# A change to a kernel

A Trainium2 kernel in raw Bass. Each change is traced through the code before it is run; then its result is given, and at the end why.

## The inputs

From the reference program:

~~~python
D_MODEL = 1024
BATCH = 1
SEQ = 256
DEPTH = 1
DEC_BATCH = 8
DEC_SEQ = 4
PAST_LEN = 256
PAGE_SIZE = 128
HEAD_DIM = 64
MIX_WIDTH = D_MODEL
SB_WIDTH = MIX_WIDTH // 2
NSA_WIDTH = MIX_WIDTH - SB_WIDTH
H_SB = SB_WIDTH // HEAD_DIM
H_NSA = NSA_WIDTH // HEAD_DIM
KV_GROUPS = 2
HPG = H_NSA // KV_GROUPS
COMP_BLOCK = 32
COMP_STRIDE = 16
COMP_HID = 128
SEL_BLOCK = 64
TOP_N = 8
WINDOW = 512
Q_BLOCK = 128
PEER_HEADS = 8
N_KEYS = 128
N_EXPERTS = N_KEYS * N_KEYS
PEER_TOPK = 16
D_KEY = 256
TOK_CHUNK = 256
ALPHA = (2.0 * DEPTH) ** 0.25
BETA = (8.0 * DEPTH) ** -0.25
LN_EPS = 1e-5
NEG = -1e30
FORCE = 1e4
SCALE = HEAD_DIM ** -0.5
OFF_SBKV = SB_WIDTH
OFF_QB = 3 * SB_WIDTH
OFF_NSAKV = OFF_QB + NSA_WIDTH
OFF_WIN = OFF_NSAKV + 4 * KV_GROUPS * HEAD_DIM
OFF_GATE = OFF_WIN + 2 * KV_GROUPS * HEAD_DIM
IN_COLS = OFF_GATE + 3 * H_NSA
kernel_name = 'hybrid_stickbreak_nsa_peer_step'
_drawn_inputs = setup_inputs
def setup_inputs(seed: int = 0) -> dict:
    key = jax.random.key(seed)
    ks = jax.random.split(key, 20)
    nrm = lambda k, shape, scale: jax.random.normal(k, shape, jnp.float32) * scale
    n_pages = PAST_LEN // PAGE_SIZE
    n_used = DEC_BATCH * n_pages
    n_pool = n_used + max(1, n_used // 4)
    win_buf = min(WINDOW, PAST_LEN)
    page_table = jax.random.permutation(ks[0], n_pool)[:n_used].reshape(DEC_BATCH, n_pages).astype(jnp.int32)
    return {
        'x_prompt': nrm(ks[1], (BATCH, SEQ, D_MODEL), 1.0),
        'x_sample': nrm(ks[2], (DEC_BATCH, DEC_SEQ, D_MODEL), 1.0),
        'cache_sb_kv': nrm(ks[3], (DEPTH, n_pool, PAGE_SIZE, 2, H_SB, HEAD_DIM), 1.0),
        'cache_nsa_kv': nrm(ks[4], (DEPTH, n_pool, PAGE_SIZE, 4, KV_GROUPS, HEAD_DIM), 1.0),
        'cache_win_kv': nrm(ks[5], (DEPTH, DEC_BATCH, win_buf, 2, KV_GROUPS, HEAD_DIM), 1.0),
        'page_table': page_table,
        'w_in': nrm(ks[6], (DEPTH, D_MODEL, IN_COLS), D_MODEL ** -0.5),
        'cmp_pe': nrm(ks[7], (DEPTH, 2, COMP_BLOCK, HEAD_DIM), 0.1),
        'cmp_w1': nrm(ks[8], (DEPTH, 2, COMP_BLOCK, HEAD_DIM, COMP_HID), (COMP_BLOCK * HEAD_DIM) ** -0.5),
        'cmp_w2': nrm(ks[9], (DEPTH, 2, COMP_HID, HEAD_DIM), COMP_HID ** -0.5),
        'mix_norm_g': 1.0 + nrm(ks[10], (DEPTH, MIX_WIDTH), 0.02),
        'w_out': nrm(ks[11], (DEPTH, MIX_WIDTH, D_MODEL), BETA * MIX_WIDTH ** -0.5),
        'ln1_g': 1.0 + nrm(ks[12], (DEPTH, D_MODEL), 0.02),
        'ln1_b': nrm(ks[13], (DEPTH, D_MODEL), 0.02),
        'peer_w_q': nrm(ks[14], (DEPTH, D_MODEL, PEER_HEADS * D_KEY), D_MODEL ** -0.5),
        'peer_sub_keys': nrm(ks[15], (DEPTH, PEER_HEADS, 2, N_KEYS, D_KEY // 2), (D_KEY // 2) ** -0.5),
        'peer_u': nrm(ks[16], (DEPTH, N_EXPERTS, D_MODEL), D_MODEL ** -0.5),
        'peer_v': nrm(ks[17], (DEPTH, N_EXPERTS, D_MODEL), BETA),
        'ln2_g': 1.0 + nrm(ks[18], (DEPTH, D_MODEL), 0.02),
        'ln2_b': nrm(ks[19], (DEPTH, D_MODEL), 0.02),
    }
def setup_inputs(seed=0):
    import zlib
    import numpy as np
    out = dict(_drawn_inputs(seed))
    spreads = {}
    factors = {}
    for name, (base, spread) in spreads.items():
        noise = np.random.default_rng([zlib.crc32(name.encode()), seed]).standard_normal(out[name].shape)
        drawn = base * np.exp(spread * noise) if base else spread * noise
        out[name] = __import__('jax').numpy.asarray(drawn.astype(out[name].dtype))
    for name, factor in factors.items():
        out[name] = (out[name] * factor).astype(out[name].dtype)
    return out
~~~

## The kernel

This version passes the check below. Parts that the changes do not touch are left out, as marked.

~~~python
from contextlib import ExitStack
import numpy as np
import concourse.bass as bass
from concourse import mybir
F32 = mybir.dt.float32
F32R = mybir.dt.float32r
I32 = mybir.dt.int32
U32 = mybir.dt.uint32
ALU = mybir.AluOpType
ACT = mybir.ActivationFunctionType
AX = mybir.AxisListType.X
D = 1024
KD = D // 128
TP = 256
NB = 8
TS = 4
T = TP + NB * TS
TOK = [(0, 128), (128, 128), (256, 32)]
PAST = 256
PAGES = NB * 2
HD = 64
# ... lines 22 to 25 left out
NC_ = 15
NSEQ = 1 + NB
ZT = 23
KA, VA, QB, CK, SK, SV, WK, WV, GT = 4, 8, 12, 16, 18, 19, 20, 21, 22
NE = 128
# ... lines 31 to 35 left out
def constants():
# ... lines 37 to 50 left out
    bias = np.zeros((128, 8, 2, NC_))
# ... lines 52 to 77 left out
    cb, ct = (col % 64) // 8, col % 4
# ... lines 79 to 86 left out
    order, at, parts = {}, 0, []
# ... lines 88 to 95 left out
NLIVE = sum(CONST[n][1] for n in ("ident", "ones", "iota", "rowoff", "rowlen"))
def trunk(nc, xT, w_in, w_gate, w_out, w_q, keysT, uT, v, w1, pe_cmp, w2, vecs, cache_sb, cache_nsa,
# ... lines 98 to 100 left out
    with ctx:
# ... lines 102 to 104 left out
        def at(name, shape, where, dt=F32):
            return nc.alloc_sbuf_tensor_at(name, [shape[0]] + list(shape[1:]), dt, offset=base + 4 * where)
        def bump(words):
            placed[0] += (words + 15) // 16 * 16
            return placed[0] - (words + 15) // 16 * 16
# ... lines 110 to 113 left out
            return n
        at_con = bump(NCONST)
        con = at("con", [128, NCONST], at_con)
        vec = at("vec", [128, 5, KD], bump(5 * KD))
        pt = at("pt", [1, PAGES], bump(PAGES), I32)
        ring = at("ring", [128, 4, D], bump(4 * D))
        at_x = bump(KD * T)
        at_h = bump(KD * T)
        at_a = bump(NE * T)
        at_w1 = bump(4096)
        rest = bump(256)
# ... lines 125 to 133 left out
        at_e = o + PAGES * 512
        sqb = kvs[:, 0:KD, 512:512 + T]
        o += PAGES * 1024
# ... lines 137 to 159 stand in the diff
        o += 256
        wg = at("wg", [128, KD, 24], o)
# ... lines 162 to 164 left out
        grow = at("grow", [128, 2, 3], o)
        gtmp = at("gtmp", [128, 2, 24], o + 16)
# ... lines 167 to 173 stand in the diff
        zb = at("zb", [128, 768], at_cmp)
        lb = at("lb", [128, 768], at_cmp + 768)
        sp_ = at("sp_", [128, 768], at_cmp + 1536)
        ab = at("ab", [128, 768], at_cmp + 2304)
        wb = at("wb", [128, 768], at_cmp + 3072)
        ptc = at("ptc", [NC_, 8, TP], at_cmp)
        sc_ = at("sc_", [128, 16, NC_], at_cmp + 3840)
        ptns = at("ptns", [32, 2, 256], at_w1 + 3072)
        ptcs = at("ptcs", [NC_, 256], at_w1 + 3584)
        ssc = at("ssc", [128, 2, NC_], at_w1 + 3840)
# ... lines 184 to 188 left out
        h_hi = at("h_hi", [128, KD, T], at_h, F32R)
        h_lo = at("h_lo", [128, KD, T], at_con + NLIVE, F32R)
# ... lines 191 to 215 left out
        gates = at("gates", [128, NE, T], at_a)
        u_out = at("u_out", [128, 2, T], at_x)
        slotT = at("slotT", [128, 3, T], at_x + 2 * T)
# ... lines 219 to 227 stand in the diff
        ps = ctx.enter_context(nc.psum_tensor("ps", [128, 8, 512], F32))
        def k(name, rows=128):
            a, n = CONST[name]
            return con[0:rows, a:a + n]
        def sem(name):
            return ctx.enter_context(nc.semaphore(name))
        con_in, small_in, pt_in, cmp_in, nsk_in, win_in, keys_in = map(
            sem, ("con_in", "small_in", "pt_in", "cmp_in", "nsk_in", "win_in", "keys_in"))
        x_in = [sem(f"x_in{q}") for q in range(4)]
        kv_in = [sem(f"kv_in{q}") for q in range(4)]
        x_h, x_l, o_h, o_l = map(sem, ("x_h", "x_l", "o_h", "o_l"))
# ... lines 239 to 245 stand in the diff
            "ss_half", "ss_qk", "ss_ln", "ss_sp", "ss_tri", "ss_arg", "ss_w", "ss_pv", "ss_o"))
        nc_qk, nc_s, nc_e, nc_p, nc_t, nc_pt = map(sem, ("nc_qk", "nc_s", "nc_e", "nc_p", "nc_t", "nc_pt"))
        np_qk, np_s, np_e, np_p, np_t, np_pt, np_pv, np_o = map(sem, (
            "np_qk", "np_s", "np_e", "np_p", "np_t", "np_pt", "np_pv", "np_o"))
        ns_qk, ns_r, ns_t, ns_s, ns_e, ns_p, ns_tb, ns_pt, ns_pv, ns_o = map(sem, (
            "ns_qk", "ns_r", "ns_t", "ns_s", "ns_e", "ns_p", "ns_tb", "ns_pt", "ns_pv", "ns_o"))
        rm_sq, rm_mm, rm_sd, rm_on = map(sem, ("rm_sq", "rm_mm", "rm_sd", "rm_on"))
        m_pre = sem("m_pre")
        ln_mm, ln_c, ln_sq, ln_v, ln_sd, ln_g, ln_h = map(sem, (
            "ln_mm", "ln_c", "ln_sq", "ln_v", "ln_sd", "ln_g", "ln_h"))
        h_h, h_l, q_sb, s_mm, s_sb = map(sem, ("h_h", "h_l", "q_sb", "s_mm", "s_sb"))
        part_hi, part_lo, w_mm = map(sem, ("part_hi", "part_lo", "w_mm"))
        rt_exp_in, rt_exp, rt_pick, rt_t, rt_slot = map(sem, ("rt_exp_in", "rt_exp", "rt_pick", "rt_t", "rt_slot"))
        u_act, one_ready, g_mm, g_sb = map(sem, ("u_act", "one_ready", "g_mm", "g_sb"))
        spill = [sem(f"spill{r}") for r in range(2)]
        a_full = [sem(f"a_full{r}") for r in range(4)]
        y_mul, y_h, y_l = map(sem, ("y_mul", "y_h", "y_l"))
        dve_link, act_link = map(sem, ("dve_link", "act_link"))
        out_y, out_kv, out_win = map(sem, ("out_y", "out_kv", "out_win"))
        N_IN, N_OUT, N_Q = GT, KD, 16
        AT_OUT, AT_Q = N_IN, N_IN + N_OUT
        AT_U = AT_Q + N_Q
        AT_V = AT_U + NE
        def filled(n):
            return n % 4, 16 * (n // 4 + 1)
        U_ALONE = NE - T // 8
        def place(n):
            return n % 4 if n < AT_U + U_ALONE else 4 + n % 2
        block = ctx.enter_context(nc.Block())
        @block.sync
        def _(sp):
            def load(n, src):
                if n >= 4:
                    sp.wait_ge(part_lo, 2 * (n - 3))
                sp.dma_start(ring[:, n % 4, :], src).then_inc(full[n % 4], 16)
# ... lines 281 to 291 stand in the diff
                load(AT_Q + n, w_q[n])
            tile = lambda t, i, r: t[bass.ds(4 * i + r, 1)].rearrange("a p c -> (a p) c")
            def store(r, act_done, dst):
                sp.wait_ge(u_act, act_done)
                sp.dma_start(dst, u_out[:, r % 2, :]).then_inc(spill[r % 2], 16)
# ... lines 297 to 300 left out
            with sp.Fori(2, NE // 4) as i:
                for r in range(4):
                    sp.wait_ge(part_lo, 8 * i + 2 * (AT_U + r - 3))
                    sp.dma_start(ring[:, (AT_U + r) % 4, :], tile(uT, i, r)).then_inc(full[(AT_U + r) % 4], 16)
                    store(r, 4 * i + r - 1, tile(a_dram, i - 2 + r // 2, (r + 2) % 4))
# ... lines 306 to 317 stand in the diff
                    sp.dma_start(ring[:, (AT_V + r) % 4, :], tile(v, i, r)).then_inc(full[(AT_V + r) % 4], 16)
                    sp.wait_ge(y_l, 4 * i + r - 3)
                    sp.dma_start(a_in[:, r, :], tile(a_dram, i, r)).then_inc(a_full[r], 16)
            for c in range(0, KD, 2):
                sp.wait_ge(ln_h, c + 2)
                sp.dma_start(y_out[:, c:c + 2, :], sqb[:, c:c + 2, :]).then_inc(out_y, 16)
            sp.wait_ge(out_y, 16 * KD // 2)
            sp.wait_ge(out_kv, 32)
            sp.wait_ge(out_win, 48)
# ... lines 327 to 334 stand in the diff
            nc.gpsimd.memset(qbd_a[:, :, :, :], 0.0)
            nc.gpsimd.memset(qbd_b[:, :, :], 0.0).then_inc(zero_done, 1)
# ... lines 337 to 339 left out
            for n in range(PAGES):
                b, p = n // 2, n % 2
                pool.dma_start(cmpT[:, 2 + 2 * b:4 + 2 * b, :, 64 * p:64 * p + 64].rearrange("p g k n -> p (g k) n"),
                               src(cache_cmp, n).rearrange("a p g k n -> (a p) (g k) n")).then_inc(cmp_in, 16)
            pool.wait_ge(w_mm, 2 * N_IN)
# ... lines 345 to 350 left out
            pool.dma_start(kv_out[:, 0:8, :], zT[:, KA:KA + 8, :]).then_inc(out_kv, 16)
            pool.dma_start(kv_out[:, 8:14, :], zT[:, CK:CK + 6, :]).then_inc(out_kv, 16)
            pool.wait_ge(v_sb, 3)
# ... lines 354 to 357 left out
            pool.wait_ge(h_l, KD)
            pool.dma_start(keys[:, :, :], keysT).then_inc(keys_in, 16)
        @block.tensor
        def _(pe):
            mm = nc.tensor.matmul
            ident = k("ident")
            pe.sem_inc(g_mm, 2)
            def parts(slot, hi_, lo_, c, bank, start, stop):
                block_ = slice(c * 128, (c + 1) * 128)
                hi, lo = w_hi[slot][:, block_], w_lo[slot][:, block_]
# ... lines 368 to 375 stand in the diff
                    if kd % 4 == 3:
                        ins.then_inc(w_mm, 1)
                    between(kd)
# ... lines 379 to 393 stand in the diff
            ins.then_inc(gate_mm, 1)
            pe.wait_ge(con_in, 16)
            pe.wait_ge(z_sb, 4 + ZT)
            for tt, (t0, n) in enumerate(TOK):
                a, b = (4, 6, 0)[tt], (5, 7, 1)[tt]
                tok = slice(t0, t0 + n)
                for j in range(4):
                    nc.tensor.transpose(ps[0:n, a, j * 128:(j + 1) * 128], zT[:, VA + j, tok], ident)
                nc.tensor.transpose(ps[0:n, b, 0:128], zT[:, SV, tok], ident)
                nc.tensor.transpose(ps[0:n, b, 128:256], zT[:, WV, tok], ident)
# ... lines 404 to 438 stand in the diff
                hp, half = h // 2, slice((h % 2) * HD, (h % 2 + 1) * HD)
                b = 1 + h % 2
                mm(ps[:, b, 0:256], zT[half, KA + hp, 0:128], zT[half, hp, 0:256], start=True, stop=True)
                mm(ps[:, b, 256:384], zT[half, KA + hp, 128:256], zT[half, hp, 128:256],
                   start=True, stop=True).then_inc(sb_qk, 1)
            def sb_sums(h):
                pe.wait_ge(sb_sp, h + 1)
                if h >= 2:
                    pe.wait_ge(sb_arg, h - 1)
                b, x = 3 + h % 2, (h % 2) * 384
                mm(ps[:, b, 0:256], k("negtri"), sp_[:, x:x + 256], start=True, stop=False)
                mm(ps[:, b, 128:256], k("negones"), sp_[:, x + 256:x + 384], start=False, stop=False)
                mm(ps[:, b, 0:128], ident, k("block"), start=False, stop=True)
                mm(ps[:, b, 256:384], k("negtri"), sp_[:, x + 256:x + 384], start=True, stop=False)
                mm(ps[:, b, 256:384], ident, k("block"), start=False, stop=True).then_inc(sb_tri, 1)
            def sb_values(h):
# ... lines 455 to 460 left out
                mm(ps[half, b, 0:256], vnat[:, 0, hp, half], wb[:, x:x + 256], start=True, stop=False)
                mm(ps[half, b, 128:256], vnat[:, 1, hp, half], wb[:, x + 256:x + 384],
# ... lines 463 to 472 stand in the diff
                        c = p * 256 + hp * 64 + h * 8
                        ins = mm(ps[:, 0, c:c + 8], kvs[:, 2 * h + p, hp * 128:(hp + 1) * 128], qbd_a[:, hp, h, :],
# ... lines 475 to 503 left out
            pe.wait_ge(nsk_in, 16 * PAGES)
# ... lines 505 to 580 left out
            pe.wait_ge(ss_w, 1)
# ... lines 582 to 622 left out
            for w in range(2):
# ... lines 624 to 634 stand in the diff
                    ins = mm(ps[:, 0, 0:T], k("ones"), x[:, c, :], start=c == 0, stop=c == KD - 1)
                ins.then_inc(ln_mm, 1)
                for c in range(KD):
                    pe.wait_ge(ln_sq, KD * n + c + 1)
# ... lines 639 to 649 stand in the diff
                if tt:
# ... lines 651 to 673 left out
            with pe.Fori(0, T // 32) as i:
                for r in range(4):
                    def pair(kd):
# ... lines 677 to 686 left out
                        ins.then_inc(g_mm, 1)
# ... lines 688 to 690 left out
            pe.wait_ge(u_act, 4 + NE)
            def experts_down(r, lows, ready, start, stop):
                pe.wait_ge(y_l, ready)
                for c in range(KD):
                    if c % 4 == 0:
                        pe.wait_ge(part_lo, lows[c // 4])
                    ins = parts(4 + r % 2, y_hi[:, r % 2, :], y_lo[:, r % 2, :], c, c, start, stop)
                    if c % 4 == 3:
                        ins.then_inc(w_mm, 1)
# ... lines 700 to 708 left out
        def _(act):
            A = nc.scalar.activation
            done = [0]
            def link(ins):
                done[0] += 1
                ins.then_inc(act_link, 1)
                act.wait_ge(act_link, done[0])
            def high(ring_slot, arrived, slot, half=None, used=None):
                act.wait_ge(full[ring_slot], arrived)
                if used is not None:
                    act.wait_ge(w_mm, used)
                x = slice(0, D) if half is None else slice(half * D // 2, (half + 1) * D // 2)
                nc.scalar.copy(w_hi[slot][:, x], ring[:, ring_slot, x]).then_inc(part_hi, 2 if half is None else 1)
            def high_of(n, used=None):
                high(*filled(n), place(n), used=used)
            high_of(0)
            for c in range(KD):
                act.wait_ge(x_in[c // 2], 16)
                nc.scalar.copy(x_hi[:, c, :], xTs[:, c, :]).then_inc(x_h, 1)
# ... lines 728 to 730 left out
            with act.Fori(0, 4) as i:
                for r in range(4):
                    act.wait_ge(w_mm, 8 * i + 2 * (r + 1))
                    nc.scalar.copy(zT[:, bass.ds(4 * i + r, 1), :], ps[:, r:r + 1, 0:T]).then_inc(z_sb, 1)
                    high(r, 16 * i + 32, r)
            for c in range(16, N_IN):
                act.wait_ge(w_mm, 2 * (c + 1))
                nc.scalar.copy(zT[:, c, :], ps[:, c % 4, 0:T]).then_inc(z_sb, 1)
# ... lines 739 to 741 left out
            nc.scalar.copy(zT[0:24, GT, :], ps[0:24, 2, 0:T]).then_inc(z_sb, 1)
            for tt, (t0, n) in enumerate(TOK):
                a, b = (4, 6, 0)[tt], (5, 7, 1)[tt]
                act.wait_ge(v_mm, tt + 1)
                nc.scalar.copy(vnat[0:n, tt, 0:4, :], ps[0:n, a, :].rearrange("p (a b) -> p a b", b=128))
                nc.scalar.copy(vnat[0:n, tt, 4:6, :], ps[0:n, b, 0:256].rearrange("p (a b) -> p a b", b=128))
# ... lines 748 to 767 stand in the diff
                if h >= 2:
                    act.wait_ge(sb_arg, h - 1)
                nc.scalar.copy(zb[:, x], ps[:, 1 + h % 2, 0:384])
                ins = A(lb[:, x], ps[:, 1 + h % 2, 0:384], ACT.Abs)
                ins.then_inc(sb_zc, 1)
                act.wait_ge(sb_zc, h + 1)
                link(A(lb[:, x], lb[:, x], ACT.Exp, scale=-1.0))
                A(lb[:, x], lb[:, x], ACT.Ln, bias=1.0).then_inc(sb_ln, 1)
            def sb_exp(h):
                x = slice((h % 2) * 384, (h % 2) * 384 + 384)
                act.wait_ge(sb_arg, h + 1)
# ... lines 779 to 786 stand in the diff
            act.wait_ge(ss_qk, 1)
            act.wait_ge(sb_arg, 8)
            parts = ((slice(0, 128), slice(0, 512), 0), (slice(0, 32), slice(512, 768), 7))
# ... lines 790 to 799 left out
            A(sc_[:, :, :], sc_[:, :, :], ACT.Exp).then_inc(nc_e, 1)
# ... lines 801 to 804 left out
            ins.then_inc(ss_w, 1)
# ... lines 806 to 819 left out
            for n in range(8):
# ... lines 821 to 834 left out
                nc.scalar.copy(ptb[:, n % 2, :, :], ps[:, 4:6, 0:384]).then_inc(np_pt, 1)
            act.wait_ge(ns_tb, 1)
            nc.scalar.copy(ptss[:, :, :], ps[:, 2:4, :])
            nc.scalar.copy(ptns[:, :, :], ps[0:32, 0, :].rearrange("p (a b) -> p a b", b=256))
            nc.scalar.copy(ptcs[:, :], ps[0:NC_, 1, 0:256]).then_inc(ns_pt, 1)
# ... lines 840 to 846 stand in the diff
            act.wait_ge(rm_sd, 1)
            A(srow[:, :], srow[:, :], ACT.Sqrt).then_inc(rm_sd, 1)
            act.wait_ge(ns_o, 1)
            act.wait_ge(np_o, 4)
            for c in range(4, KD):
                A(sqb[:, c, :], oT[:, c, :], ACT.Square).then_inc(rm_sq, 1)
            for c in range(4):
                act.wait_ge(rm_on, c + 1)
                nc.scalar.copy(o_hi[:, c, :], oT[:, c, :]).then_inc(o_h, 1)
            act.wait_ge(rm_sd, 3)
            A(rrow[:, :], rrow[:, :], ACT.Sqrt).then_inc(rm_sd, 1)
# ... lines 858 to 867 stand in the diff
                    A(sqb[:, c, :], x[:, c, :], ACT.Square).then_inc(ln_sq, 1)
                act.wait_ge(ln_sd, 2 * n + 1)
                A(srow[:, :], srow[:, :], ACT.Sqrt).then_inc(ln_sd, 1)
                for c in range(KD):
                    act.wait_ge(ln_g, KD * n + c + 1)
                    A(out[:, c, :], x[:, c, :], ACT.Identity, bias=vec[:, b, c:c + 1]).then_inc(done, 1)
# ... lines 874 to 877 left out
            for m in range(N_Q):
                act.wait_ge(w_mm, 2 * (AT_Q + m + 1))
                nc.scalar.copy(qT[:, m, :], ps[:, m % 4, 0:T]).then_inc(q_sb, 1)
# ... lines 881 to 883 left out
            def gelu(i, r, first=0):
                act.wait_ge(w_mm, 8 * i + 2 * (AT_U + first + r + 1))
                if first + r >= 2:
                    act.wait_ge(spill[r % 2], 32 * i + 16 * ((first + r) // 2))
                A(u_out[:, r % 2, :], ps[:, r, 0:T], ACT.Gelu_apprx_tanh).then_inc(u_act, 1)
            def gelu_then_high(i, r, first=0):
                gelu(i, r, first)
                n = AT_U + first + r + 4
                slot, value = filled(n)
# ... lines 893 to 904 left out
            for tt, (t0, n) in enumerate(TOK):
                A(pick[0:n, tt, 2, :], pick[0:n, tt, 2, :], ACT.Exp).then_inc(rt_exp, 1)
            for r in range(8):
                if r == 4:
                    for c in range(3):
                        act.wait_ge(rt_t, c + 1)
                        nc.scalar.copy(slotT[:, c, :], ps[:, 4 + c, 0:T]).then_inc(rt_slot, 1)
# ... lines 912 to 915 left out
            with act.Fori(0, T // 32) as i:
                for r in range(4):
                    slot, value = filled(AT_U + U_ALONE + r + 2)
                    for half in range(2):
# ... lines 920 to 922 left out
                        act.wait_ge(g_mm, 16 * i + (2 + 4 * r + 2 * half + 2))
# ... lines 924 to 926 left out
            def high_y(r, ready, used=None):
                act.wait_ge(y_mul, ready)
                if used is not None:
                    act.wait_ge(w_mm, used)
                nc.scalar.copy(y_hi[:, r % 2, :], a_in[:, r % 4, :]).then_inc(y_h, 1)
            def highs_down(i, j):
                slot, value = filled(AT_V + j)
                used = 8 * i + 2 * (AT_V + j - 2)
# ... lines 935 to 942 stand in the diff
                for j in range(4, 8):
                    highs_down(i, j)
            norm_act(1, yT, 4, sqb, ln_h)
        @block.vector
        def _(dve):
            V = nc.vector
            done = [0]
            def link(ins):
                done[0] += 1
                ins.then_inc(dve_link, 1)
                dve.wait_ge(dve_link, done[0])
            def low(highs, ring_slot, slot, half=None):
                dve.wait_ge(part_hi, highs)
                x = slice(0, D) if half is None else slice(half * D // 2, (half + 1) * D // 2)
                V.tensor_tensor(w_lo[slot][:, x], ring[:, ring_slot, x], w_hi[slot][:, x].bitcast(F32),
                                ALU.subtract).then_inc(part_lo, 2 if half is None else 1)
            lows = [0]
            def low_next():
                n = lows[0]
                low(2 * (n + 1), n % 4, place(n))
                lows[0] = n + 1
            low_next()
            for c in range(KD):
                dve.wait_ge(x_h, c + 1)
                V.tensor_tensor(x_lo[:, c, :], xTs[:, c, :], x_hi[:, c, :].bitcast(F32), ALU.subtract).then_inc(x_l, 1)
# ... lines 968 to 979 stand in the diff
            for g in range(2):
                half = slice(g * HD, (g + 1) * HD)
                V.tensor_copy(qbd_a[half, :, :, g * 4:(g + 1) * 4],
                              zT[half, 0:4, TP:T].rearrange("p h (b t) -> p h b t", t=TS))
# ... lines 984 to 989 stand in the diff
                link(V.reciprocal(gnat[rows, tt, :], gnat[rows, tt, :]))
# ... lines 991 to 1004 left out
            for h in range(8):
# ... lines 1006 to 1011 left out
                V.tensor_tensor(ab[:, x:x + 384], zb[:, x:x + 384], ps[:, 3 + h % 2, 0:384],
                                ALU.add).then_inc(sb_arg, 1)
# ... lines 1014 to 1021 left out
            V.tensor_tensor(sp_[0:32, 512:768], sp_[0:32, 512:768], k("keepn", 32), ALU.mult).then_inc(ss_sp, 1)
# ... lines 1023 to 1035 left out
            V.tensor_tensor(ab[0:32, 512:768], zb[0:32, 512:768], ps[0:32, 4, 0:256], ALU.add).then_inc(ss_arg, 1)
# ... lines 1037 to 1063 left out
            def np_bias(n):
# ... lines 1065 to 1068 left out
                else:
                    dve.wait_ge(ckv_sb, 2)
# ... lines 1071 to 1118 left out
            for g in range(2):
                half = slice(g * HD, (g + 1) * HD)
# ... lines 1121 to 1129 stand in the diff
            for g in range(2):
                half = slice(g * HD, (g + 1) * HD)
                ins = V.tensor_copy(oT[half, 4:8, TP:T].rearrange("p r (b t) -> p b r t", t=TS),
# ... lines 1133 to 1137 left out
            def o_low(c):
                dve.wait_ge(o_h, c + 1)
                V.tensor_tensor(o_lo[:, c, :], oT[:, c, :], o_hi[:, c, :].bitcast(F32), ALU.subtract).then_inc(o_l, 1)
# ... lines 1141 to 1145 left out
            V.tensor_scalar(rrow[:, :], ps[:, 3, 0:T], 1.0 / 512, EPS, ALU.mult, ALU.add).then_inc(rm_sd, 1)
# ... lines 1147 to 1149 left out
            link(V.reciprocal(rrow[:, :], rrow[:, :]))
            for c in range(4, KD):
# ... lines 1152 to 1159 stand in the diff
                for c in range(KD):
                    V.tensor_tensor(x[:, c, :], x[:, c, :], srow[:, :], ALU.subtract).then_inc(ln_c, 1)
                dve.wait_ge(ln_v, n + 1)
                V.tensor_scalar(srow[:, :], ps[:, 1, 0:T], 1.0 / D, EPS, ALU.mult, ALU.add).then_inc(ln_sd, 1)
                dve.wait_ge(ln_sd, 2 * n + 2)
                link(V.reciprocal(rrow[:, :], srow[:, :]))
                for c in range(KD):
# ... lines 1167 to 1173 stand in the diff
                    low_next()
            norm(0, xTs, 1)
            for c in range(KD):
                dve.wait_ge(h_h, c + 1)
                V.scalar_tensor_tensor(h_lo[:, c, :], xTs[:, c, :], vec[:, 2, c:c + 1], h_hi[:, c, :].bitcast(F32),
                                       ALU.add, ALU.subtract).then_inc(h_l, 1)
            while lows[0] < AT_U + 4:
                low_next()
            for tt, (t0, n) in enumerate(TOK):
                R = slice(0, n)
                dve.wait_ge(s_sb, tt + 1)
                def top16(values, out, where):
                    link(V.max(out[:, 0:8], values))
                    V.max_index(where[:, 0:8], out[:, 0:8], values)
                    link(V.match_replace(values, out[:, 0:8], values, -3.0e38))
                    link(V.max(out[:, 8:16], values))
# ... lines 1190 to 1196 stand in the diff
                    w = ROWLEN[i]
                    V.tensor_tensor(cand[R, :, ROWOFF[i]:ROWOFF[i] + w], s2[:, :, 0:w],
                                    s1[:, :, i:i + 1].to_broadcast([n, 8, w]), ALU.add)
                V.tensor_tensor(cand[R, :, ROWOFF[5]:ROWOFF[8]].rearrange("p h (i j) -> p h i j", j=2),
                                s1[:, :, 5:8].unsqueeze(3).to_broadcast([n, 8, 3, 2]),
                                s2[:, :, 0:2].unsqueeze(2).to_broadcast([n, 8, 3, 2]), ALU.add)
                link(V.tensor_tensor(cand[R, :, ROWOFF[8]:NCAND], s1[:, :, 8:16],
# ... lines 1204 to 1221 stand in the diff
                pick_from(pick[R, tt, 0, :], dlt[R, :, 0, :].unsqueeze(2).to_broadcast(four))
# ... lines 1223 to 1228 stand in the diff
                pick_from(pick[R, tt, 1, :], dlt[R, :, 1, :].unsqueeze(2).to_broadcast(four))
            assert lows[0] <= AT_U + U_ALONE - 4
            while lows[0] < AT_U + U_ALONE - 4:
# ... lines 1232 to 1248 left out
            with dve.Fori(0, T // 32) as i:
                for r in range(4):
                    for q in range(4):
                        t0 = 8 * r + 2 * q
                        dve.wait_ge(g_mm, 16 * i + (4 * r + q + 1))
# ... lines 1254 to 1264 left out
            def weigh(r, j, arrived):
                dve.wait_ge(a_full[r], arrived)
                V.tensor_tensor(a_in[:, r, :].unsqueeze(1), a_in[:, r, :].unsqueeze(1), gates[:, j, :],
                                ALU.mult).then_inc(y_mul, 1)
            def low_y(r, ready):
                dve.wait_ge(y_h, ready)
                V.tensor_tensor(y_lo[:, r % 2, :], a_in[:, r % 4, :], y_hi[:, r % 2, :].bitcast(F32),
                                ALU.subtract).then_inc(y_l, 1)
# ... lines 1273 to 1287 left out
            with dve.Fori(1, NE // 4 - 1) as i:
                for r in range(4):
# ... lines 1290 to 1298 stand in the diff
                                       ALU.mult, ALU.add).then_inc(m_pre, 1)
            norm(1, yT, 3)
# ... lines 1301 to 1366 left out
~~~

## The check

Each version is built for the chip and then run in the instruction-level simulator with its race detector on. The run must end, and the outputs must be finite and agree with the reference within bounds. A version can fail by a data race, a semaphore race, a deadlock, NaN or inf, wrong values, a read of memory that it has not written, or a refusal by the build. The simulator fills memory that was never written with NaN and refuses most reads of bytes that still belong to an earlier tile.

## Change 1, to the kernel above

~~~diff
--- before.py
+++ after.py
@@ -137,23 +137,23 @@
         nsk = at("nsk", [128, PAGES, 256], o)
         o += PAGES * 256
         at_cmp = o
-        cmpT = at("cmpT", [128, 2 * NSEQ, 2, 128], o)
+        cmpT = at("cmpT", [128, 2 * NSEQ + 1, 2, 128], o)
         o_hi = at("o_hi", [128, KD, T], o, F32R)
         o_lo = at("o_lo", [128, KD, T], o + KD * T, F32R)
-        o += 2 * 2 * NSEQ * 128
+        pes = cmpT[:, 2 * NSEQ, :, :]
+        o += 2 * (2 * NSEQ + 1) * 128
         zT = at("zT", [128, ZT, T], o)
         spb = at("spb", [128, 2, 2, PAST + 32], o + VA * T)
         srow = at("srow", [128, T], o)
         rrow = at("rrow", [128, T], o + T)
         o += ZT * T
         oT = at("oT", [128, KD, T], o)
+        hdn = at("hdn", [128, 2, 2 * NSEQ * NC_], o)
         o += KD * T
         ckT = at("ckT", [128, NSEQ, NC_], o)
         o += 144
         cv = at("cv", [NC_, NSEQ, 128], o)
         o += NSEQ * 128
-        hdn = at("hdn", [128, 2, 2 * NSEQ * NC_], o)
-        o += 544
         qbd_a = at("qbd_a", [128, 4, NB, 8], o)
         o += 256
         qbd_b = at("qbd_b", [128, NB, 32], o)
@@ -167,7 +167,6 @@
         o += 64
         assert o <= at_a + NE * T, (o, at_a + NE * T)
         w1s = at("w1s", [128, 2, 16, 128], at_w1)
-        pes = at("pes", [128, 2, 16], rest)
         w2s = at("w2s", [128, 2, HD], rest + 32)
         cb = at("cb", [128, 2], rest + 160)
         gnat = at("gnat", [128, 3, 24], rest + 176)
@@ -219,9 +218,9 @@
         one_a = at("one_a", [128, 2, 2, 128], at_x + 5 * T)
         one_b = [at("one_b0", [128, 2, 128], at_x + 5 * T + 512), at("one_b1", [128, 2, 128], rest)]
         assert at_x + 5 * T + 768 <= at_h
-        a_in = at("a_in", [128, 4, T], at_x)
-        y_hi = at("y_hi", [128, 2, T], at_x + 4 * T, F32R)
-        y_lo = at("y_lo", [128, 2, T], at_x + 6 * T, F32R)
+        y_hi = at("y_hi", [128, 2, T], at_x, F32R)
+        y_lo = at("y_lo", [128, 2, T], at_x + 2 * T, F32R)
+        a_in = at("a_in", [128, 4, T], at_x + 4 * T)
         assert at_x + 8 * T <= at_h
         yT = at("yT", [128, KD, T], at_e)
         a_dram = nc.dram_tensor("activations", [NE, 128, T], F32, kind="Internal").ap()
@@ -239,7 +238,7 @@
         full = [sem(f"ring_full{r}") for r in range(4)]
         gate_mm, z_sb, v_mm, v_sb, gate_sb, q_ready, cmp_ready, zero_done = map(sem, (
             "gate_mm", "z_sb", "v_mm", "v_sb", "gate_sb", "q_ready", "cmp_ready", "zero_done"))
-        cb_mm, ch_mm, ch_sb, ckv_mm, ckv_sb = map(sem, ("cb_mm", "ch_mm", "ch_sb", "ckv_mm", "ckv_sb"))
+        pe_zero, ch_mm, ch_sb, ckv_mm, ckv_sb = map(sem, ("pe_zero", "ch_mm", "ch_sb", "ckv_mm", "ckv_sb"))
         sb_qk, sb_zc, sb_ln, sb_sp, sb_tri, sb_arg, sb_w, sb_pv, sb_o = map(sem, (
             "sb_qk", "sb_zc", "sb_ln", "sb_sp", "sb_tri", "sb_arg", "sb_w", "sb_pv", "sb_o"))
         ss_half, ss_qk, ss_ln, ss_sp, ss_tri, ss_arg, ss_w, ss_pv, ss_o = map(sem, (
@@ -281,11 +280,10 @@
             load(0, w_in[0])
             for q in range(4):
                 sp.dma_start(xTs[:, 2 * q:2 * q + 2, :], xT[:, 2 * q:2 * q + 2, :]).then_inc(x_in[q], 16)
-            for n in range(1, 4):
+            for n in range(1, N_IN):
                 load(n, w_in[n])
-            sp.dma_start(con[:, :], consts).then_inc(con_in, 16)
-            for n in range(4, N_IN):
-                load(n, w_in[n])
+                if n == 8:
+                    sp.dma_start(con[:, :], consts).then_inc(con_in, 16)
             for n in range(N_OUT):
                 load(AT_OUT + n, w_out[n])
             for n in range(N_Q):
@@ -306,12 +304,15 @@
             for n in range(NE, NE + 6):
                 if n < NE + 4:
                     load(AT_U + n, v[n - NE])
+                if n == NE + 5:
+                    for r in range(2):
+                        sp.wait_ge(spill[r], 16 * 2)
+                    sp.wait_ge(g_mm, 2 + T // 2)
+                    for r in range(4):
+                        sp.dma_start(a_in[:, r, :], a_dram[r]).then_inc(a_full[r], 16)
                 store(n, 4 + n - 5, a_dram[n - 6])
             for r in range(2):
                 sp.wait_ge(spill[r], 16 * NE // 2)
-            sp.wait_ge(g_mm, 2 + T // 2)
-            for r in range(4):
-                sp.dma_start(a_in[:, r, :], a_dram[r]).then_inc(a_full[r], 16)
             with sp.Fori(1, NE // 4) as i:
                 for r in range(4):
                     sp.wait_ge(part_lo, 8 * i + 2 * (AT_V + r - 3))
@@ -327,8 +328,11 @@
         @block.gpsimd
         def _(pool):
             pool.dma_start(pt[:, :], page_table).then_inc(pt_in, 16)
+            pool.wait_ge(full[2], 16)
             pool.dma_start(w1s[:, :, :, :], w1).then_inc(small_in, 16)
-            pool.dma_start(pes[:, :, :], pe_cmp).then_inc(small_in, 16)
+            nc.gpsimd.memset(pes, 0.0).then_inc(pe_zero, 1)
+            pool.wait_ge(pe_zero, 1)
+            pool.dma_start(pes[:, :, 0:16], pe_cmp).then_inc(cmp_in, 16)
             pool.dma_start(w2s[:, :, :], w2).then_inc(small_in, 16)
             pool.dma_start(vec[:, :, :], vecs).then_inc(small_in, 16)
             pool.dma_start(wg[:, :, :], w_gate).then_inc(small_in, 16)
@@ -368,8 +372,10 @@
                 mm(ps[:, bank, 0:T], hi, hi_, start=start, stop=False)
                 mm(ps[:, bank, 0:T], hi, lo_, start=False, stop=False)
                 return mm(ps[:, bank, 0:T], lo, hi_, start=False, stop=stop)
-            def project(slot, x, bank, lows, between=lambda kd: None):
-                for kd in range(KD):
+            def project(slot, x, bank, lows, between=lambda kd: None, kds=range(KD), x_low=None):
+                for kd in kds:
+                    if x_low is not None:
+                        pe.wait_ge(x_low, kd + 1)
                     if kd % 4 == 0:
                         pe.wait_ge(part_lo, lows[kd // 4])
                     ins = parts(slot, x[0][:, kd, :], x[1][:, kd, :], kd, bank, kd == 0, kd == KD - 1)
@@ -379,15 +385,14 @@
             def halves(i, m):
                 return 8 * i + (2 * m + 1), 8 * i + (2 * m + 2)
             x_parts, o_parts, h_parts = (x_hi, x_lo), (o_hi, o_lo), (h_hi, h_lo)
-            pe.wait_ge(x_l, KD)
             with pe.Fori(0, 5) as i:
                 for r in range(4):
                     pe.wait_ge(z_sb, 4 * i + r + 1)
-                    project(r, x_parts, r, halves(i, r))
+                    project(r, x_parts, r, halves(i, r), x_low=None if r else x_l)
             for c in range(20, N_IN):
                 pe.wait_ge(z_sb, c + 1)
                 project(c % 4, x_parts, c % 4, halves(0, c))
-            pe.wait_ge(small_in, 16 * 5)
+            pe.wait_ge(small_in, 16 * 4)
             pe.wait_ge(z_sb, GT + 1)
             for kd in range(KD):
                 ins = mm(ps[0:24, 2, 0:T], wg[:, kd, :], xTs[:, kd, :], start=kd == 0, stop=kd == KD - 1)
@@ -404,35 +409,8 @@
                 if tt == 2:
                     nc.tensor.transpose(ps[0:n, b, 256:384], zT[:, WK, tok], ident)
                 nc.tensor.transpose(ps[0:n, b, 384:408], zT[0:24, GT, tok], ident[0:24, 0:24]).then_inc(v_mm, 1)
-            for j in range(2):
-                for m in range(16):
-                    ins = mm(ps[:, 2, j:j + 1], w1s[:, j, m, :], pes[:, j, m:m + 1], start=m == 0, stop=m == 15)
-            ins.then_inc(cb_mm, 1)
-            pe.wait_ge(cmp_ready, 1)
-            pe.wait_ge(cmp_in, 16 * PAGES)
-            for j in range(2):
-                for m in range(16):
-                    blocks = cmpT[:, :, j, m:m + 8 * (NC_ - 1) + 1:8]
-                    ins = mm(ps[:, 3 + j, 0:2 * NSEQ * NC_], w1s[:, j, m, :], blocks, start=m == 0, stop=m == 15)
-                ins.then_inc(ch_mm, 1)
-                if j == 0:
-                    pe.wait_ge(v_sb, 1)
-            pe.wait_ge(ch_sb, 1)
+            pe.wait_ge(q_ready, 1)
             pe.wait_ge(v_sb, 3)
-            hd = hdn[:, :, :].rearrange("p j (s g n) -> p j s g n", g=2, n=NC_)
-            for g in range(2):
-                ins = mm(ps[g * HD:(g + 1) * HD, 5, 0:NSEQ * NC_], w2s[:, 0, :], hd[:, 0, :, g, :],
-                         start=True, stop=True)
-            ins.then_inc(ckv_mm, 1)
-            pe.wait_ge(ch_sb, 2)
-            for s in range(NSEQ):
-                for g in range(2):
-                    c = (s % 4) * 128 + g * HD
-                    ins = mm(ps[0:NC_, (6, 7, 0)[s // 4], c:c + HD], hd[:, 1, s, g, :], w2s[:, 1, :],
-                             start=True, stop=True)
-            ins.then_inc(ckv_mm, 1)
-            pe.wait_ge(q_ready, 1)
-            pe.wait_ge(ckv_sb, 2)
             def sb_scores(h):
                 if h >= 2:
                     pe.wait_ge(sb_zc, h - 1)
@@ -463,10 +441,33 @@
                    start=False, stop=True).then_inc(sb_pv, 1)
             sb_scores(0)
             sb_scores(1)
-            sb_sums(0)
+            pe.wait_ge(cmp_ready, 1)
+            pe.wait_ge(cmp_in, 16 * (PAGES + 1))
+            for j in range(2):
+                for m in range(16):
+                    blocks = cmpT[:, :, j, m:m + 8 * (NC_ - 1) + 1:8]
+                    ins = mm(ps[:, 5 + j, 0:(2 * NSEQ + 1) * NC_], w1s[:, j, m, :], blocks, start=m == 0, stop=m == 15)
+                ins.then_inc(ch_mm, 1)
+                if j == 0:
+                    sb_sums(0)
+            pe.wait_ge(ch_sb, 1)
+            hd = hdn[:, :, :].rearrange("p j (s g n) -> p j s g n", g=2, n=NC_)
+            for g in range(2):
+                ins = mm(ps[g * HD:(g + 1) * HD, 7, 0:NSEQ * NC_], w2s[:, 0, :], hd[:, 0, :, g, :],
+                         start=True, stop=True)
+            ins.then_inc(ckv_mm, 1)
+            pe.wait_ge(ch_sb, 2)
+            for s in range(NSEQ):
+                for g in range(2):
+                    c = (s % 4) * 128 + g * HD
+                    ins = mm(ps[0:NC_, (0, 5, 6)[s // 4], c:c + HD], hd[:, 1, s, g, :], w2s[:, 1, :],
+                             start=True, stop=True)
+            ins.then_inc(ckv_mm, 1)
             for h in range(8):
                 if h + 2 < 8:
                     sb_scores(h + 2)
+                if h == 0:
+                    pe.wait_ge(ckv_sb, 2)
                 pe.wait_ge(kv_in[h // 2], 64)
                 for p in range(2):
                     for hp in range(4):
@@ -624,11 +625,12 @@
                 ins = nc.tensor.transpose(ps[:, 6, w * 128:(w + 1) * 128], os_[:, w, :], ident)
             ins.then_inc(ns_t, 1)
             rms_sums(1)
-            pe.wait_ge(o_l, KD)
-            for c in range(KD):
-                if c >= 4:
-                    pe.wait_ge(m_pre, c - 3)
-                project(place(AT_OUT + c), o_parts, 4 + c % 4, halves(0, AT_OUT + c))
+            for kds in (range(4), range(4, KD)):
+                for c in range(4):
+                    project(place(AT_OUT + c), o_parts, 4 + c, halves(0, AT_OUT + c), kds=kds, x_low=o_l)
+            for c in range(4, KD):
+                pe.wait_ge(m_pre, c - 3)
+                project(place(AT_OUT + c), o_parts, c, halves(0, AT_OUT + c))
             def norm_sums(n, x):
                 for c in range(KD):
                     pe.wait_ge(m_pre, KD * n + c + 1)
@@ -639,11 +641,10 @@
                     ins = mm(ps[:, 1, 0:T], k("ones"), sqb[:, c, :], start=c == 0, stop=c == KD - 1)
                 ins.then_inc(ln_v, 1)
             norm_sums(0, xTs)
-            pe.wait_ge(h_l, KD)
             with pe.Fori(0, N_Q // 4) as i:
                 for r in range(4):
                     pe.wait_ge(q_sb, 4 * i + r + 1)
-                    project((AT_Q + r) % 4, h_parts, r, halves(i, AT_Q + r))
+                    project((AT_Q + r) % 4, h_parts, r, halves(i, AT_Q + r), x_low=None if r else h_l)
             pe.wait_ge(keys_in, 16)
             pe.wait_ge(q_sb, 4 + 16)
             for tt, (t0, n) in enumerate(TOK):
@@ -748,20 +749,6 @@
                 if tt == 2:
                     nc.scalar.copy(knat[:, :], ps[0:n, b, 256:384])
                 A(gnat[0:n, tt, :], ps[0:n, b, 384:408], ACT.Exp, scale=-1.0).then_inc(v_sb, 1)
-            act.wait_ge(cb_mm, 1)
-            link(nc.scalar.copy(cb[:, :], ps[:, 2, 0:2]))
-            for j in range(2):
-                act.wait_ge(ch_mm, j + 1)
-                A(hdn[:, j, :], ps[:, 3 + j, 0:2 * NSEQ * NC_], ACT.Gelu_apprx_tanh,
-                  bias=cb[:, j:j + 1]).then_inc(ch_sb, 1)
-            act.wait_ge(ckv_mm, 1)
-            nc.scalar.copy(ckT[:, :, :], ps[:, 5, 0:NSEQ * NC_].rearrange("p (s n) -> p s n", n=NC_)).then_inc(ckv_sb, 1)
-            act.wait_ge(ckv_mm, 2)
-            for m in range(3):
-                w = min(4, NSEQ - 4 * m)
-                ins = nc.scalar.copy(cv[:, 4 * m:4 * m + w, :],
-                                     ps[0:NC_, (6, 7, 0)[m], 0:w * 128].rearrange("p (s n) -> p s n", n=128))
-            ins.then_inc(ckv_sb, 1)
             def sb_soft(h):
                 x = slice((h % 2) * 384, (h % 2) * 384 + 384)
                 act.wait_ge(sb_qk, h + 1)
@@ -779,8 +766,25 @@
                 if h >= 2:
                     act.wait_ge(sb_pv, h - 1)
                 A(wb[:, x], ab[:, x], ACT.Exp).then_inc(sb_w, 1)
+            def hidden(j):
+                act.wait_ge(ch_mm, j + 1)
+                link(nc.scalar.copy(cb[:, j:j + 1], ps[:, 5 + j, 2 * NSEQ * NC_:2 * NSEQ * NC_ + 1]))
+                A(hdn[:, j, :], ps[:, 5 + j, 0:2 * NSEQ * NC_], ACT.Gelu_apprx_tanh,
+                  bias=cb[:, j:j + 1]).then_inc(ch_sb, 1)
             sb_soft(0)
-            for h in range(8):
+            sb_soft(1)
+            hidden(0)
+            hidden(1)
+            act.wait_ge(ckv_mm, 1)
+            nc.scalar.copy(ckT[:, :, :], ps[:, 7, 0:NSEQ * NC_].rearrange("p (s n) -> p s n", n=NC_)).then_inc(ckv_sb, 1)
+            act.wait_ge(ckv_mm, 2)
+            for m in range(3):
+                w = min(4, NSEQ - 4 * m)
+                ins = nc.scalar.copy(cv[:, 4 * m:4 * m + w, :],
+                                     ps[0:NC_, (0, 5, 6)[m], 0:w * 128].rearrange("p (s n) -> p s n", n=128))
+            ins.then_inc(ckv_sb, 1)
+            sb_exp(0)
+            for h in range(1, 8):
                 if h + 1 < 8:
                     sb_soft(h + 1)
                 sb_exp(h)
@@ -840,7 +844,7 @@
             act.wait_ge(ss_o, 1)
             for c in range(4):
                 A(sqb[:, c, :], oT[:, c, :], ACT.Square).then_inc(rm_sq, 1)
-            for n in range(AT_OUT, AT_OUT + 2):
+            for n in range(AT_OUT, AT_OUT + 4):
                 high_of(n)
             act.wait_ge(ns_pv, 1)
             nc.scalar.copy(os_[:, :, :], ps[:, 4:6, 0:128]).then_inc(ns_r, 1)
@@ -858,10 +862,8 @@
             for c in range(4, KD):
                 act.wait_ge(rm_on, c + 1)
                 nc.scalar.copy(o_hi[:, c, :], oT[:, c, :]).then_inc(o_h, 1)
-            for n in range(AT_OUT + 2, AT_OUT + 4):
-                high_of(n)
             for n in range(AT_OUT, AT_Q):
-                high_of(n + 4, 2 * (n + 1))
+                high_of(n + 4, 2 * AT_OUT + 4 + n - AT_OUT + 1 if n < AT_OUT + 4 else 2 * (n + 1))
             def norm_act(n, x, b, out, done):
                 for c in range(KD):
                     act.wait_ge(ln_c, KD * n + c + 1)
@@ -935,8 +937,9 @@
                 high(slot, 16 * i + value, 4 + j % 2, 0, used + 1)
                 high_y(j, 4 * i + j + 1, used + 2)
                 high(slot, 16 * i + value, 4 + j % 2, 1, used + 2)
-            high_y(0, 1)
-            high_y(1, 2)
+            for j in range(2):
+                act.wait_ge(spill[j], 16 * NE // 2)
+                high_y(j, j + 1)
             for j in range(2, 4):
                 highs_down(0, j)
             with act.Fori(0, NE // 4 - 1) as i:
@@ -968,12 +971,6 @@
             while lows[0] < N_IN:
                 low_next()
             dve.wait_ge(z_sb, 4 + ZT)
-            for g in range(2):
-                for par in range(2):
-                    for j in range(2):
-                        ins = V.tensor_copy(cmpT[par * HD:(par + 1) * HD, g, j, :],
-                                            zT[g * HD:(g + 1) * HD, CK + j, par:TP:2])
-            ins.then_inc(cmp_ready, 1)
             link(V.tensor_scalar(zT[:, 0:4, :], zT[:, 0:4, :], SCALE, None, ALU.mult))
             link(V.tensor_scalar(zT[:, QB:QB + 4, :], zT[:, QB:QB + 4, :], SCALE, None, ALU.mult))
             dve.wait_ge(zero_done, 1)
@@ -984,6 +981,12 @@
                 ins = V.tensor_copy(qbd_b[half, :, g * 16:(g + 1) * 16].rearrange("p b (r t) -> p b r t", t=TS),
                                     zT[half, QB:QB + 4, TP:T].rearrange("p r (b t) -> p b r t", t=TS))
             ins.then_inc(q_ready, 1)
+            for g in range(2):
+                for par in range(2):
+                    for j in range(2):
+                        ins = V.tensor_copy(cmpT[par * HD:(par + 1) * HD, g, j, :],
+                                            zT[g * HD:(g + 1) * HD, CK + j, par:TP:2])
+            ins.then_inc(cmp_ready, 1)
             dve.wait_ge(v_sb, 3)
             for rows, tt in ((slice(0, 128), slice(0, 2)), (slice(0, 32), slice(2, 3))):
                 link(V.tensor_scalar(gnat[rows, tt, :], gnat[rows, tt, :], 1.0, None, ALU.add))
@@ -1121,9 +1124,9 @@
                 ins = V.tensor_copy(oT[half, 0:4, TP:T].rearrange("p h (b t) -> p h b t", t=TS),
                                     ps[half, 7, 0:256].rearrange("p (h b g t) -> p h b g t", h=4, b=NB, g=2)[:, :, :, g, :])
             ins.then_inc(ss_o, 1)
-            low_next()
-            low_next()
-            dve.wait_ge(small_in, 16 * 5)
+            for q in range(4):
+                low_next()
+            dve.wait_ge(small_in, 16 * 4)
             dve.wait_ge(rm_mm, 1)
             V.tensor_scalar(srow[:, :], ps[:, 7, 0:T], 1.0 / 512, EPS, ALU.mult, ALU.add).then_inc(rm_sd, 1)
             dve.wait_ge(ns_t, 1)
@@ -1152,8 +1155,6 @@
                 scaled(c)
             for c in range(3, KD):
                 o_low(c)
-            for q in range(2):
-                low_next()
             def norm(n, x, g):
                 dve.wait_ge(ln_mm, n + 1)
                 link(V.tensor_scalar(srow[:, :], ps[:, 0, 0:T], 1.0 / D, None, ALU.mult))
@@ -1167,7 +1168,7 @@
                     V.scalar_tensor_tensor(x[:, c, :], x[:, c, :], vec[:, g, c:c + 1], rrow[:, :],
                                            ALU.mult, ALU.mult).then_inc(ln_g, 1)
             for c in range(KD):
-                dve.wait_ge(w_mm, 2 * (AT_OUT + c + 1))
+                dve.wait_ge(w_mm, 2 * AT_OUT + (4 + c + 1 if c < 4 else 2 * (c + 1)))
                 V.scalar_tensor_tensor(xTs[:, c, :], xTs[:, c, :], ALPHA, ps[:, 4 + c % 4, 0:T],
                                        ALU.mult, ALU.add).then_inc(m_pre, 1)
                 if c < KD - 1:
@@ -1190,7 +1191,8 @@
                     link(V.max_index(where[:, 8:16], out[:, 8:16], values))
                 for c in range(16):
                     top16(sT[R, tt, c, :], val[R, c // 2, c % 2, :], idx[R, c // 2, c % 2, :])
-                    low_next()
+                    if c % 4:
+                        low_next()
                 link(V.tensor_copy(idf[R, :, :, :], idx[R, :, :, :]))
                 s1, s2 = val[R, :, 0, :], val[R, :, 1, :]
                 for i in range(5):
@@ -1204,18 +1206,21 @@
                                      s2[:, :, 0:1].to_broadcast([n, 8, 8]), ALU.add))
                 for h in range(8):
                     top16(cand[R, h, :], topv[R, h, :], pos[R, h, :])
-                    low_next()
+                    if h % 4:
+                        low_next()
                 V.tensor_tensor(pick[R, tt, 2, :].rearrange("p (h k) -> p h k", k=TOPK), topv[R, :, :],
                                 topv[R, :, 0:1].to_broadcast([n, 8, TOPK]), ALU.subtract).then_inc(rt_exp_in, 1)
                 link(V.tensor_copy(posf[R, :], pos[R, :, :].rearrange("p h k -> p (h k)")))
                 V.tensor_copy(dlt[R, :, :, 0:1], idf[R, :, :, 0:1])
                 link(V.tensor_tensor(dlt[R, :, :, 1:TOPK], idf[R, :, :, 1:TOPK], idf[R, :, :, 0:TOPK - 1], ALU.subtract))
                 many = [n, 8 * TOPK, TOPK]
+                low_next()
                 link(V.tensor_tensor(step[R, :, :], posf[R, :].unsqueeze(2).to_broadcast(many),
                                      k("rowoff")[R, :].unsqueeze(1).to_broadcast(many), ALU.is_ge))
                 def pick_from(out, steps):
                     link(V.tensor_tensor(prod[R, :, :].rearrange("p (h k) i -> p h k i", k=TOPK),
                                          step[R, :, :].rearrange("p (h k) i -> p h k i", k=TOPK), steps, ALU.mult))
+                    low_next()
                     link(V.tensor_reduce(out, prod[R, :, :], AX, ALU.add))
                 four = [n, 8, TOPK, TOPK]
                 low_next()
@@ -1223,6 +1228,7 @@
                 low_next()
                 pick_from(rowo[R, :], k("rowlen")[R, :].unsqueeze(1).unsqueeze(1).to_broadcast(four))
                 link(V.tensor_tensor(posf[R, :], posf[R, :], rowo[R, :], ALU.subtract))
+                low_next()
                 link(V.tensor_tensor(step[R, :, :], posf[R, :].unsqueeze(2).to_broadcast(many),
                                      k("iota")[R, 0:TOPK].unsqueeze(1).to_broadcast(many), ALU.is_ge))
                 low_next()
@@ -1290,9 +1296,10 @@
                     lows_down(i, r)
             for r in range(4):
                 lows_down(0, NE - 4 + r, r < 3)
-            V.tensor_tensor(yT[:, :, :], h_hi[:, :, :].bitcast(F32), h_lo[:, :, :].bitcast(F32), ALU.add
-                            ).then_inc(y_mul, 1)
-            dve.wait_ge(y_mul, NE + 1)
+                c = slice(2 * r, 2 * r + 2)
+                V.tensor_tensor(yT[:, c, :], h_hi[:, c, :].bitcast(F32), h_lo[:, c, :].bitcast(F32), ALU.add
+                                ).then_inc(y_mul, 1)
+            dve.wait_ge(y_mul, NE + 4)
             for c in range(KD):
                 dve.wait_ge(w_mm, 2 * (AT_V + NE) - 1 + c // 4)
                 V.scalar_tensor_tensor(yT[:, c, :], yT[:, c, :], ALPHA, ps[:, c, 0:T],
~~~

### Trace

1. Hunks in order.
- Layout: `cmpT` grows to 19 slots, with `pes` as slot 18. `hdn` moves onto `oT`, and `pes` leaves `rest`. `y_hi`, `y_lo` and `a_in` swap places in at_x.
- Semaphores: `cb_mm` becomes `pe_zero`.
- SP: `con` loads after weight 8, and the first four `a_in` loads move earlier.
- Pool: waits `full[2]`, memsets `pes`, then DMAs it on `cmp_in`. `small_in` totals 4 loads.
- PE: x, o and h waits become per chunk. The compression matmuls move after `sb_scores(0)` and `sb_scores(1)`, using banks 5, 6, 7, 0. The out projection is split into two passes.
- ACT: `sb_soft(0)` and `sb_soft(1)` go before `hidden`, and the out highs are regrouped.
- DVE: the `cmpT` copies follow `q_ready`. Low parts are rescheduled, and the `yT` sum is split in four.

2. Space. `cmpT` grows by 256 words and the removal of `hdn` returns 544, so the offsets after `hdn`'s old place fall by 288. The assertion on `o` only gets easier.

3. Is the `pes` slot computed correctly? It is `cmpT[:, 18, :, :]`, zeroed and then filled in columns 0:16. Pool waits `pe_zero` 1 between the two. For each m the moving operand takes columns m, m+8, ..., m+112, at most 127. That gives 19*15 = 285 columns per matmul, inside one bank. Column 270 is slot 18, n = 0, so it sums `w1s[m]` times pe[m] over m. ACT copies exactly 270:271 into `cb[:, j:j+1]`, links, and uses it as bias. The 16 page loads plus pes give `cmp_in` 16*17, which PE awaits. The bias arithmetic closes.

4. Does `hdn` on `oT` collide? It needs 540 words of 2304. PE reads it in the two ckv matmul groups. The sb values that lead to writes of `oT` come from `sb_values`, later in the PE stream, so their results follow those reads. The Trainium skill's TensorE page states that matmuls start and complete in program order, which supports this.

5. PSUM banks of the moved block. Scores use 1 and 2, `sb_sums(0)` uses 3, and hidden uses 5 and 6. Group 7 holds ckT, and cv uses 0, 5, 6. PE waits `v_sb` 3 first, so the vnat reads of banks 4 to 7 and 0, 1 are over. The cv writes to 5 and 6 follow `ch_sb` 2, after both Gelu reads. Bank 0 is reused by the kvs scores only after `ckv_sb` 2. Banks close.

6. Which bytes does `sb_soft` write? Layout lines: `at_cmp = o`, `cmpT = at("cmpT", ..., o)`, then `zb = at("zb", [128, 768], at_cmp)`, `lb` at +768, `sp_` at +1536, `ab` at +2304, `wb` at +3072. One cmpT slot is 256 words, so zb covers slots 0 to 2, lb slots 3 to 5, and sp_ slots 6 to 8. Apart from `cmpT`'s added slot, these declarations are unchanged. Lines 162 to 164, between the two assignments, are left out; no printed line rebinds `at_cmp`.

7. Was this overlap ordered before? The old PE stream waited `ckv_sb` 2 before `sb_scores(0)`, and the old ACT stream placed all hidden and ckv work before `sb_soft(0)`. Thus every read of `cmpT` preceded the first zb write. Both orders are removed.

8. Is there a replacement order? New PE: `pe.wait_ge(q_ready, 1)`, `v_sb` 3, then `sb_scores(0)` increments `sb_qk` to 1. ACT's `sb_soft(0)` waits `sb_qk` 1 and issues `nc.scalar.copy(zb[:, x], ...)` into words 0 to 383 and Abs into lb, words 768 to 1151. DVE increments `q_ready` first and only afterwards writes `cmpT[.., g, j, :]` for g = 0, 1, words 0 to 511. No wait joins ACT's zb write to that DVE write, nor to PE's `cmp_ready` and `cmp_in` waits. The Pool page loads into slots 2 to 17 are likewise unordered with zb and lb.

9. Do the matmul reads follow or precede? j = 0 reads all slots at columns in half j = 0: slot 0 words 0 to 127, slot 1 words 256 to 383, slot 3 words 768 to 895. ACT may be writing all of these. After j = 0, PE runs `sb_sums(0)`, which waits `sb_sp` 1. Its operand `sp_[:, 0:384]` is built from head 0's results, so zb, lb and sp_ have been written by then. Then j = 1 reads slot 0 words 128 to 255 (zb), slot 3 words 896 to 1023 (lb) and slot 6 words 1664 to 1791 (sp_). The data for the values compression are therefore replaced on every schedule. `sb_soft(1)` additionally writes words 384 to 767 with nothing ordering it against either j.

10. Could a DVE wait hide it? DVE writes cmpT, then waits `v_sb` 3, and reads zb for head 0 later. That orders DVE's own later work but not ACT's earlier zb write. The overlap stands.

11. Out projection counts. Pass one adds 4 to `w_mm`, and pass two adds 4. For chunk c < 4 both DVE and ACT expect 2*22 + 4 + c + 1, which is the second pass's increment. For c = 4 they expect 2*(22+5) = 54, which is 44 + 10. Both agree. Four highs and four lows exist before either pass, so there is no cycle.

12. Early `a_in` load. At n = NE+5 SP waits `spill[0]` and `spill[1]` at 32. Stores up to NE-2 were issued, and gelu had waited on much higher spill counts, so records 0 to 3 have landed. `a_in` at words 4T to 8T clears u_out (0 to 2T), and `g_mm` 2+T/2 covers one_a. `y_hi` over u_out waits for the full spill counts. The four yT increments match `NE + 4`.

13. Weighing. The bias column, banks, counts and tail loads hold. The scratch zb/lb/sp_ laid over `cmpT` no longer waits for the compression to finish. ACT writes and DVE, DMA and PE accesses meet in the same SBUF words with nothing between them. Wrong values would also follow, but the unordered access is met first by the race detector. The forecast is a data race in SBUF at `sb_soft(0)` against `cmpT`.

Verdict before the run: it fails with a data race (chance of passing: 4 in 100).

### Result

The version read memory that it had not written, or went out of bounds.

~~~text
RuntimeError: Attempt to read data for sbuf tensor cmpT_59 (id: 16) accessed memory that's potentially conflicting with
  - zb_80 (line 106, 
~~~

## Trying a fix

Steps 6 to 9 found it: `cmpT_59` (id 16) is read after `zb_80` took its words; the message is cut after line 106. `sb_soft(0)` must await `ch_mm` 2, so `sb_sums(0)` follows both groups. Separately, early `yT` increments likely satisfy `high_y` before `weigh`; `link` replaces them.

~~~diff
--- before.py
+++ after.py
@@ -449,6 +449,5 @@
                     ins = mm(ps[:, 5 + j, 0:(2 * NSEQ + 1) * NC_], w1s[:, j, m, :], blocks, start=m == 0, stop=m == 15)
                 ins.then_inc(ch_mm, 1)
-                if j == 0:
-                    sb_sums(0)
+            sb_sums(0)
             pe.wait_ge(ch_sb, 1)
             hd = hdn[:, :, :].rearrange("p j (s g n) -> p j s g n", g=2, n=NC_)
@@ -772,4 +771,5 @@
                 A(hdn[:, j, :], ps[:, 5 + j, 0:2 * NSEQ * NC_], ACT.Gelu_apprx_tanh,
                   bias=cb[:, j:j + 1]).then_inc(ch_sb, 1)
+            act.wait_ge(ch_mm, 2)
             sb_soft(0)
             sb_soft(1)
@@ -1298,7 +1298,5 @@
                 lows_down(0, NE - 4 + r, r < 3)
                 c = slice(2 * r, 2 * r + 2)
-                V.tensor_tensor(yT[:, c, :], h_hi[:, c, :].bitcast(F32), h_lo[:, c, :].bitcast(F32), ALU.add
-                                ).then_inc(y_mul, 1)
-            dve.wait_ge(y_mul, NE + 4)
+                link(V.tensor_tensor(yT[:, c, :], h_hi[:, c, :].bitcast(F32), h_lo[:, c, :].bitcast(F32), ALU.add))
             for c in range(KD):
                 dve.wait_ge(w_mm, 2 * (AT_V + NE) - 1 + c // 4)
~~~

`ch_mm` 2 follows every `cmpT` read and, through `cmp_ready` and `cmp_in`, every write, so `zb`, `lb` and `sp_` come later. Both score groups still precede compression. PE reaches `sb_sums(0)` after signalling ACT, so no wait closes a cycle. The four `link` calls keep `y_mul` for `weigh` alone and order `yT` before its use. The early out highs rest on left-out placements of `w_hi`; a fault there could now show. Chance of passing: 72 in 100.

The patched version passed the check.

The run confirms that the patched version passes, in the check only (it was not run on a chip). The first two edits cure the shared-words fault: the scratch is written only after `ch_mm` 2. They give up the overlap of `sb_soft(0)`, `sb_soft(1)` and `sb_sums(0)` with the hidden matmuls. The `link` edit guesses at the unprinted body of `lows_down`, and no run tested it alone; the pass does not show that it was needed.

## Why change 1 failed

The check's own rule decides: most reads of bytes that hold another tile's data are refused, and the read of `cmpT` here was. In the kernel before the change, `ckv_sb` 2 on PE came before `sb_scores(0)`, so the compression had finished with `cmpT` before the scratch laid over it was first written. By the code, a chip could also compress overwritten values (not run).

The trace in hindsight. Steps 6 to 9 reach the cause. Step 13 went wrong: "the unordered access is met first by the race detector" was assumed. Its "with nothing between them" is also too broad, because `sb_sp` 1 puts head 0's scratch writes before the j = 1 reads, as step 9 had found. Step 9's "on every schedule" goes too far, since step 8 had found the writes into `cmpT` unordered with those into the scratch, and a late copy or page load could land last. But step 9 had shown both `sb_sums(0)` and the j = 1 matmuls reading shared words after both tiles had written them. One of the two reads must therefore meet the other tile's bytes, and that refusal should have been weighed beside the race.

Step 12 closed `NE + 4` on the total alone. The new `yT` increments on `y_mul` stand between `lows_down(0, NE - 4 + r, r < 3)` calls, while `high_y` waits on `y_mul` for weighed records. If those calls still weigh, as the third argument suggests (the body is not printed), a `yT` increment can meet a wait meant for a weighing. That is likely a second fault, but no run showed it. In the patched version the sums go through `link`, so they no longer raise `y_mul`.

To carry over. When work is moved across a phase boundary, list the buffers that share words with the ones it uses and check that every read and write of the shared words under the old name is still ordered before the first write of them under the new one. If the order of the code forces the read after the overwrite, forecast a read of another tile's data rather than a race.
